# A change to a kernel

A Trainium2 kernel in Tile. Each change is traced through the code before it is run; then its result is given, and at the end why.

## The inputs

From the reference program:

~~~python
D_MODEL = 2048
BATCH = 1
SEQ = 512
DEPTH = 1
D_MIX = D_MODEL
D_RWKV = D_MIX // 2
RWKV_HEAD = 64
RWKV_HEADS = D_RWKV // RWKV_HEAD
D_POOL = D_MIX - D_RWKV
POOL_WINDOWS = (2, 4, 8, 16)
N_POOL_GROUPS = len(POOL_WINDOWS)
POOL_GROUP = D_POOL // N_POOL_GROUPS
DECAY_LORA = max(32, int(round(1.8 * D_RWKV ** 0.5 / 32)) * 32)
AAA_LORA = max(32, int(round(1.8 * D_RWKV ** 0.5 / 32)) * 32)
GATE_LORA = max(32, int(round(0.6 * D_RWKV ** 0.8 / 32)) * 32)
RWKV_SPLITS = (D_RWKV, 2 * D_RWKV, 3 * D_RWKV, 3 * D_RWKV + DECAY_LORA, 3 * D_RWKV + DECAY_LORA + AAA_LORA)
N_RWKV_COLS = 3 * D_RWKV + DECAY_LORA + AAA_LORA + GATE_LORA
D_IN = N_RWKV_COLS + D_POOL
D_FF = ((8 * D_MODEL // 3 + 255) // 256) * 256
CONV_WIDTH = 3
N_MOD = 6
RMS_EPS = 1e-6
GN_EPS = 64e-5
L2_EPS = 1e-12
kernel_name = 'hymba_rwkv7_pool_convffn_adaln'
_drawn_inputs = setup_inputs
def setup_inputs(seed: int = 0) -> dict:
    key = jax.random.key(seed)
    ks = jax.random.split(key, 27)
    L = DEPTH
    def nrm(k, shape, scale):
        return jax.random.normal(k, shape, jnp.float32) * scale
    ratio = jnp.arange(D_RWKV, dtype=jnp.float32) / (D_RWKV - 1)
    w0 = (-7.0 + 5.0 * ratio ** 0.85 + 0.5)[None, :] + nrm(ks[5], (L, D_RWKV), 0.1)
    return {
        'x': nrm(ks[0], (BATCH, SEQ, D_MODEL), 1.0),
        'c': nrm(ks[1], (BATCH, D_MODEL), 1.0),
        'w_ada': nrm(ks[2], (L, D_MODEL, N_MOD * D_MODEL), D_MODEL ** -0.5),
        'b_ada': nrm(ks[3], (L, N_MOD * D_MODEL), 0.01),
        'norm1_g': 1.0 + nrm(ks[4], (L, D_MODEL), 0.05),
        'w_in': nrm(ks[6], (L, D_MODEL, D_IN), D_MODEL ** -0.5),
        'mu_shift': jax.random.uniform(ks[7], (L, N_RWKV_COLS), jnp.float32),
        'w0': w0,
        'w2': nrm(ks[8], (L, DECAY_LORA, D_RWKV), 0.5 * DECAY_LORA ** -0.5),
        'a0': nrm(ks[9], (L, D_RWKV), 0.1),
        'a2': nrm(ks[10], (L, AAA_LORA, D_RWKV), AAA_LORA ** -0.5),
        'g2': nrm(ks[11], (L, GATE_LORA, D_RWKV), GATE_LORA ** -0.5),
        'k_k': 0.85 + nrm(ks[12], (L, D_RWKV), 0.05),
        'k_a': 1.0 + nrm(ks[13], (L, D_RWKV), 0.05),
        'r_k': nrm(ks[14], (L, RWKV_HEADS, RWKV_HEAD), 0.1),
        'ln_x_w': 1.0 + nrm(ks[15], (L, D_RWKV), 0.05),
        'ln_x_b': nrm(ks[16], (L, D_RWKV), 0.01),
        'pool_w': nrm(ks[17], (L, N_POOL_GROUPS, POOL_GROUP, POOL_GROUP), POOL_GROUP ** -0.5),
        'pool_b': nrm(ks[18], (L, N_POOL_GROUPS, POOL_GROUP), 0.01),
        'pool_scale': 1.0 + nrm(ks[19], (L, D_POOL), 0.05),
        'w_out': nrm(ks[20], (L, D_MIX, D_MODEL), D_MIX ** -0.5),
        'norm2_g': 1.0 + nrm(ks[21], (L, D_MODEL), 0.05),
        'w_up': nrm(ks[22], (L, D_MODEL, 2 * D_FF), D_MODEL ** -0.5),
        'conv_w': nrm(ks[23], (L, CONV_WIDTH, 2 * D_FF), CONV_WIDTH ** -0.5),
        'conv_b': nrm(ks[24], (L, 2 * D_FF), 0.01),
        'w_down': nrm(ks[25], (L, D_FF, D_MODEL), D_FF ** -0.5),
        'norm_f_g': 1.0 + nrm(ks[26], (D_MODEL,), 0.05),
    }
def setup_inputs(seed=0):
    import zlib
    import numpy as np
    out = dict(_drawn_inputs(seed))
    spreads = {}
    factors = {'b_ada': 3.512,
     'w2': 2.745,
     'a0': 5.366,
     'ln_x_w': 4.883,
     'ln_x_b': 46.041,
     'pool_b': 8.0,
     'pool_scale': 2.686,
     'conv_b': 8.0}
    for name, (base, spread) in spreads.items():
        noise = np.random.default_rng([zlib.crc32(name.encode()), seed]).standard_normal(out[name].shape)
        drawn = base * np.exp(spread * noise) if base else spread * noise
        out[name] = jnp.asarray(drawn.astype(out[name].dtype))
    for name, factor in factors.items():
        out[name] = (out[name] * factor).astype(out[name].dtype)
    return out
~~~

## The kernel

This version passes the check below. Parts that the changes do not touch are left out, as marked.

~~~python
from contextlib import ExitStack
import numpy as np
import concourse.bass as bass
import concourse.tile as tile
from concourse import mybir
from concourse._compat import with_exitstack
F32 = mybir.dt.float32
F32R = mybir.dt.float32r
BF16 = mybir.dt.bfloat16
AF = mybir.ActivationFunctionType
ALU = mybir.AluOpType
PSUM = bass.MemoryType.PSUM
P = 128
T = 512
D = 2048
KT = D // P
# ... lines 17 to 22 stand in the diff
COLS = {}
_n = 0
for _name, _w in (
    ("b_ada", 96), ("n1", 16), ("n2", 16), ("nf", 16), ("mu", 27), ("w0", 8), ("a0", 8),
    ("kk", 8), ("ka", 8), ("rk", 8), ("lnw", 8), ("lnb", 8), ("pb", 8), ("psc", 8),
    ("cw", 264), ("cb", 88),
):
    COLS[_name] = _n
    _n += _w
NCOL = _n
WIN_ORDER = ["T0", "T1", "T2", "r0", "k0", "v0", "u0", "u1"]
for _p in range(1, NP):
# ... lines 35 to 37 left out
def block_kernel(ctx, tc, a, out, stop=None, dbg=None):
    nc = tc.nc
    V, S, G, PE = nc.vector, nc.scalar, nc.gpsimd, nc.tensor
    cp = ctx.enter_context(tc.tile_pool(name="const", bufs=1))
    actp = ctx.enter_context(tc.tile_pool(name="act", bufs=1))
    wp = ctx.enter_context(tc.tile_pool(name="wts", bufs=2))
    vec = cp.tile([P, NCOL], F32, tag="vec", name="vec")
    nc.sync.dma_start(vec, a["vec"][:, :])
# ... lines 46 to 62 stand in the diff
        return vec[:, COLS[name] + lo : COLS[name] + hi]
    eps = cp.tile([P, 3], F32, tag="eps", name="eps")
    nc.gpsimd.memset(eps[:, 0:1], 1e-6)
    nc.gpsimd.memset(eps[:, 1:2], 64e-5)
    nc.gpsimd.memset(eps[:, 2:3], 0.0)
    drv = cp.tile([P, 27 + 8 + 8], F32, tag="drv", name="drv")
    V.tensor_scalar(drv[:, 0:27], cols("mu", 0, 27), -1.0, 1.0, op0=ALU.mult, op1=ALU.add)
    V.tensor_scalar(drv[:, 27:35], cols("ka", 0, 8), -1.0, 1.0, op0=ALU.mult, op1=ALU.add)
    V.tensor_mul(drv[:, 35:43], cols("pb", 0, 8), cols("psc", 0, 8))
    mod = cp.tile([P, 96], F32, tag="mod", name="mod")
    gsc1 = cp.tile([P, KT], F32, tag="gsc1", name="gsc1")
# ... lines 74 to 91 stand in the diff
        lo = actp.tile([P, T], F32R, tag=f"al{k}", name=f"al{k}")
        V.tensor_tensor(lo, src, hi[:, :].bitcast(F32), op=ALU.subtract)
        return hi, lo
    def rms_scale(pool, pss):
        std = pool.tile([P, T], F32, tag="std", name="std", bufs=1)
        S.activation(std, pss, AF.Sqrt, bias=eps[:, 0:1], scale=1.0 / D)
        rstd = pool.tile([P, T], F32, tag="rstd", name="rstd", bufs=1)
        V.reciprocal(rstd, std)
        return rstd
    mixd = [tc.dram_tile([P, T], F32, name=f"mixd{i}") for i in range(16)]
    first = {}
    p0ctx = ExitStack()
# ... lines 104 to 110 stand in the diff
            xt = p0.tile([P, 2, T], F32, tag=f"x{i}", name=f"x{i}")
            nc.sync.dma_start(xt, a["xT"][:, 2 * i : 2 * i + 2, :])
            xs += [xt[:, 0, :], xt[:, 1, :]]
        with tc.tile_pool(name="ps00", bufs=1, space=PSUM) as ps00:
            pst = ps00.tile([P, T], F32, tag="st", name="pst")
            for k in range(KT):
                sq = p0.tile([P, T], F32, tag="sq", name="sq", bufs=2)
                S.activation(sq, xs[k], AF.Square)
                PE.matmul(pst, ones, sq, start=k == 0, stop=k == KT - 1)
            rstd = rms_scale(p0, pst)
        ps0ctx = ExitStack()
        ps0 = ps0ctx.enter_context(tc.tile_pool(name="ps0", bufs=1, space=PSUM))
        pf = [ps0.tile([P, T], F32, tag=f"pf{i}", name=f"pf{i}") for i in range(8)]
        H = []
        for k in range(KT):
            for part in (1, 0):
                j = part * 16 + k
                wa = p0.tile([P, D], F32, tag="wa", name="wa", bufs=4)
                nc.sync.dma_start(wa, a["ada1"][j, :, :])
                jk = p0.tile([P, D], BF16, tag="jk", name="jk", bufs=1)
                V.scalar_tensor_tensor(jk, wa, 1.0, cb, op0=ALU.mult, op1=ALU.mult,
                                       accum_out=mod[:, j : j + 1])
            V.scalar_tensor_tensor(gsc1[:, k : k + 1], mod[:, 16 + k : 17 + k], b1p[:, k : k + 1],
                                   col("n1", k), op0=ALU.add, op1=ALU.mult)
            V.tensor_add(mod[:, k : k + 1], mod[:, k : k + 1], col("b_ada", k))
            V.tensor_mul(xs[k], xs[k], rstd)
# ... lines 137 to 146 stand in the diff
        if True:
            def shift(ps, m, dst):
                S.activation(dst, ps, AF.Copy, scale=drv[:, m : m + 1])
# ... lines 150 to 156 stand in the diff
            xg1 = ra.tile([P, T], F32, tag="xg1", name="xg1")
            shift(pf[1], 25, xg1)
            S.activation(xg1, xg1, AF.Sigmoid)
# ... lines 160 to 171 stand in the diff
            ps0ctx.close()
    def pool_group(gi):
        win = WINS[gi]
        zs = []
        for i in range(2):
            cur = upad[i]
            lo = 1
# ... lines 179 to 185 stand in the diff
                lo += step
                nb += 1
            z = ring("z")
            V.scalar_tensor_tensor(z, cur[:, 16:], 1.0 / win, upad[i][:, 16:], op0=ALU.mult, op1=ALU.subtract)
            V.tensor_mul(z[:, 0:win], cur[:, 16 : 16 + win], prec[:, 0:win])
# ... lines 191 to 247 stand in the diff
        cs = ra.tile([P, NC, 129], F32, tag="sg", name="cs", bufs=2)
        V.tensor_tensor_scan(cs[:, :, :].rearrange("p c t -> p (c t)"), scanm[:, :, :].rearrange("p c t -> p (c t)"),
                             sg[:, :, :].rearrange("p c t -> p (c t)"), 0.0, op0=ALU.mult, op1=ALU.add)
        mid = ra.tile([P, NC, 1], F32, tag="mid", name="mid", bufs=2)
        V.tensor_copy(mid, cs[:, :, 64:65])
        V.tensor_sub(cs, cs, mid[:, :, :].to_broadcast([P, NC, 129]))
        ep = ra.tile([P, NC, 129], F32, tag="ep", name="ep")
# ... lines 255 to 318 stand in the diff
        for s in range(14, -1, -1):
            n = 15 - s
            pv = prod[:, 0 : n * n].rearrange("p (j t) -> p j t", j=n)
            V.tensor_tensor(
                pv,
                nl[:, s : s + 1, s + 1 : 16].to_broadcast([64, n, n]),
                xyl[:, 1, s + 1 : 16, s + 1 : 16].rearrange("p t j -> p j t"),
                op=ALU.mult,
# ... lines 327 to 404 stand in the diff
                    if c:
                        V.scalar_tensor_tensor(o, pc[HS[h], 256:320], f[HS[h]], sf[HS[h], HS[h]], op0=ALU.mult, op1=ALU.add)
# ... lines 407 to 480 stand in the diff
        if acc is None:
            acc = rb.tile([P, T], F32, tag="acc", name="acc")
            S.activation(acc, src, AF.Square)
        else:
            t = rb.tile([P, T], F32, tag="t0", name="sqx", bufs=2)
            S.activation(t, src, AF.Square)
            V.tensor_add(acc, acc, t)
        return acc
    acc = None
    for fg in range(4):
        pss = [psb() for _ in range(4)]
# ... lines 492 to 510 stand in the diff
    H = []
    for k in range(KT):
        t = rb.tile([P, T], F32, tag="t0", name="h2", bufs=2)
        V.tensor_mul(t, x2[k], rstd)
        S.activation(t, t, AF.Identity, bias=mod[:, 48 + k : 49 + k], scale=gsc2[:, k : k + 1])
        H.append(split_act(k, t))
    if stop == "B":
# ... lines 518 to 529 stand in the diff
        S.activation(y, ps, AF.Identity, bias=col("cb", j), scale=col("cw", 176 + j))
        V.scalar_tensor_tensor(y[:, 1:T], ps[:, 0 : T - 1], col("cw", 88 + j), y[:, 1:T], op0=ALU.mult, op1=ALU.add)
        V.scalar_tensor_tensor(y[:, 2:T], ps[:, 0 : T - 2], col("cw", j), y[:, 2:T], op0=ALU.mult, op1=ALU.add)
        return y
    j0 = 0
    acc = None
    for gi, gn in enumerate(GROUPS):
        A = []
        for jj in range(gn):
            j = j0 + jj
            yv = conv(up_tile(2 * j), j, "t0")
            yg = conv(up_tile(2 * j + 1), 44 + j, "t1")
            S.activation(yg, yg, AF.Silu)
            V.tensor_mul(yv, yv, yg)
            hi = rb.tile([P, T], F32R, tag=f"fh{jj}", name="fh")
            S.copy(hi, yv)
# ... lines 546 to 558 stand in the diff
        j0 += gn
    pst = psb()
    PE.matmul(pst, ones, acc, start=True, stop=True)
    rstd = rms_scale(rb, pst)
    for k in range(KT):
        V.scalar_tensor_tensor(x2[k], x2[k], col("nf", k), rstd, op0=ALU.mult, op1=ALU.mult)
        nc.sync.dma_start(out[:, k, :], x2[k])
def pack(x, c, w_ada, b_ada, norm1_g, w_in, mu_shift, w0, w2, a0, a2, g2, k_k, k_a, r_k, ln_x_w, ln_x_b,
         pool_w, pool_b, pool_scale, w_out, norm2_g, w_up, conv_w, conv_b, w_down, norm_f_g):
    f = np.float32
    A = lambda t: np.asarray(t, f)
    C = np.ascontiguousarray
    o = {}
    def tall(v):
        return A(v).reshape(-1, P).T
    vec = np.zeros((P, NCOL), f)
# ... lines 575 to 577 left out
    put("b_ada", b_ada[0]); put("n1", norm1_g[0]); put("n2", norm2_g[0]); put("nf", norm_f_g)
    mu = np.zeros(27 * P, f)
    mu[: 3360] = A(mu_shift[0])
    put("mu", mu)
    put("w0", w0[0]); put("a0", a0[0]); put("kk", k_k[0]); put("ka", k_a[0]); put("rk", A(r_k[0]).reshape(-1))
    put("lnw", ln_x_w[0]); put("lnb", ln_x_b[0]); put("pb", A(pool_b[0]).reshape(-1)); put("psc", pool_scale[0])
    put("cw", A(conv_w[0]).reshape(-1)); put("cb", conv_b[0])
    o["vec"] = vec
    o["c"] = A(c)
# ... lines 587 to 593 stand in the diff
        for i, n in enumerate("rkv"):
            starts[f"{n}{p}"] = i * 1024 + p * P
        starts[f"u{p}"] = 3360 + p * P
    blk = np.zeros((35, KT, P, P), f)
    for i, n in enumerate(WIN_ORDER):
        w = 32 if n == "T2" else P
        blk[i, :, :, :w] = wi[:, starts[n] : starts[n] + w].reshape(KT, P, w)
    o["win0"] = C(blk[:8].transpose(1, 2, 0, 3)).reshape(KT, P, 8 * P)
    o["win1"] = C(blk[8:].transpose(0, 2, 1, 3)).reshape(27, P, KT * P)
    def ftiles(w):
        k, n = w.shape
        return C(w.reshape(k // P, P, n // P, P).transpose(2, 1, 0, 3)).reshape(n // P, P, k)
    o["wout"] = ftiles(A(w_out[0]))
    wu = A(w_up[0]).reshape(D, 2, NF, P).transpose(0, 2, 1, 3).reshape(D, 88 * P)
    o["wup"] = ftiles(wu)
    o["wdn"] = ftiles(A(w_down[0]))
    lora = np.zeros((NP, P, 3, P), f)
    lora[:, 0:64, 0, :] = A(w2[0]).reshape(64, NP, P).transpose(1, 0, 2)
    lora[:, 64:128, 0, :] = A(a2[0]).reshape(64, NP, P).transpose(1, 0, 2)
    lora[:, :, 1, :] = A(g2[0])[:128].reshape(P, NP, P).transpose(1, 0, 2)
    lora[:, 0:32, 2, :] = A(g2[0])[128:].reshape(32, NP, P).transpose(1, 0, 2)
    o["lora"] = lora
    o["poolw"] = C(A(pool_w[0]).reshape(4, 2, P, 256).transpose(0, 2, 1, 3))
    i = np.arange(P)
    eye = np.eye(P, dtype=f)
    bo = (i[:, None] // 64 == i[None] // 64).astype(f)
    o["cmat"] = C(np.stack([eye, bo, bo / f(64), eye - bo / f(64), np.ones((P, P), f)], 1))
    lt = (i[:, None] < i[None]).astype(f)
# ... lines 622 to 629 stand in the diff
    o["prec"] = C(np.broadcast_to(1.0 / np.arange(1, 17, dtype=f), (P, 16)))
    return o
def kernel(**inputs):
    import concourse.bacc as bacc
    from concourse.bass_utils import run_bass_kernel_spmd
    arrays = pack(**inputs)
    nc = bacc.Bacc("TRN2", target_bir_lowering=False, num_devices=1)
    args = {
# ... lines 638 to 640 left out
    out = nc.dram_tensor("out", (P, KT, T), F32, kind="ExternalOutput").ap()
# ... lines 642 to 645 left out
    return np.ascontiguousarray(y.transpose(1, 0, 2).reshape(D, T).T.reshape(1, T, D))
~~~

## The check

Each version is built for the chip and then run in the instruction-level simulator with its race detector on. The run must end, and the outputs must be finite and agree with the reference within bounds. A version can fail by a data race, a semaphore race, a deadlock, NaN or inf, wrong values, a read of memory that it has not written, or a refusal by the build. The simulator fills memory that was never written with NaN and refuses most reads of bytes that still belong to an earlier tile. Tile gives a tile its slot at its first write; tiles of one tag take their slots in the order in which the code first writes them, while other ready work may be reordered; a deadlock over slots is found when the kernel is built. The race detector takes semaphore waits and drains, with what follows from them, as order. Queue order serves between TensorE's matmuls and transposes, except in the row-tile case below; on another engine it does not order a compute instruction's write after an earlier compute instruction's read, whatever the distance. It also counts as data races, when nothing orders them, two engines on one PSUM bank and 32-partition quadrant, reads included; two matmuls from different row tiles of one tiling mode into one bank and quadrant; and two Pool instructions in which different Q7 cores both read or both write the same 16 partitions, the cores being counted from each operand's start partition. A wait on an engine's compute instruction covers its earlier compute instructions. Most reads of SBUF or PSUM bytes last written under another tensor's name are refused, padding included.

## Change 1, to the kernel above

~~~diff
--- before.py
+++ after.py
@@ -17,6 +17,7 @@
 NF = 44
 NP = 8
 NC = 4
+WC = 512
 Q = float(np.exp(-0.5))
 WINS = (2, 4, 8, 16)
 GROUPS = (8, 8, 8, 8, 8, 4)
@@ -46,17 +47,17 @@
     cmat = cp.tile([P, 5, P], F32, tag="cmat", name="cmat")
     nc.sync.dma_start(cmat, a["cmat"][:, :, :])
     ident, bones, bmean, cent, ones = (cmat[:, i, :] for i in range(5))
-    mask4 = cp.tile([P, 4, P], F32, tag="mask4", name="mask4")
-    nc.gpsimd.dma_start(mask4, a["mask4"][:, :, :])
+    masks = cp.tile([P, 4, P], F32, tag="masks", name="masks")
+    nc.sync.dma_start(masks, a["mask4"][:, :, :])
     mlev = cp.tile([P, 2, 64], F32, tag="mlev", name="mlev")
-    nc.gpsimd.dma_start(mlev, a["mlev"][:, :, :])
+    nc.sync.dma_start(mlev, a["mlev"][:, :, :])
     scanm = cp.tile([P, NC, 129], F32, tag="scanm", name="scanm")
     nc.gpsimd.memset(scanm, 1.0)
     nc.gpsimd.memset(scanm[:, :, 0:1], 0.0)
     lanei = cp.tile([64, 16, 16], F32, tag="lanei", name="lanei")
-    nc.gpsimd.dma_start(lanei, a["lanei"][:, :, :])
+    nc.sync.dma_start(lanei, a["lanei"][:, :, :])
     prec = cp.tile([P, 16], F32, tag="prec", name="prec")
-    nc.gpsimd.dma_start(prec, a["prec"][:, :])
+    nc.sync.dma_start(prec, a["prec"][:, :])
     def col(name, i):
         return vec[:, COLS[name] + i : COLS[name] + i + 1]
     def cols(name, lo, hi):
@@ -74,18 +75,26 @@
     gsc2 = cp.tile([P, KT], F32, tag="gsc2", name="gsc2")
     b1p = cp.tile([P, KT], F32, tag="b1p", name="b1p")
     V.tensor_scalar_add(b1p, cols("b_ada", 16, 32), 1.0)
-    def split_weights(src, n):
-        raw = wp.tile([P, 1024], F32, tag="wraw", name="wraw", bufs=3)
-        nc.sync.dma_start(raw[:, :n], src)
-        hi = wp.tile([P, 1024], F32R, tag="whi", name="whi")
-        S.copy(hi[:, :n], raw[:, :n])
-        lo = wp.tile([P, 1024], F32R, tag="wlo", name="wlo")
-        V.tensor_tensor(lo[:, :n], raw[:, :n], hi[:, :n].bitcast(F32), op=ALU.subtract)
+    def split_weights(src):
+        raw = wp.tile([P, WC], F32, tag="wraw", name="wraw", bufs=4)
+        nc.sync.dma_start(raw, src)
+        hi = wp.tile([P, WC], F32R, tag="whi", name="whi", bufs=3)
+        S.copy(hi, raw)
+        lo = wp.tile([P, WC], F32R, tag="wlo", name="wlo", bufs=3)
+        V.tensor_tensor(lo, raw, hi[:, :].bitcast(F32), op=ALU.subtract)
         return hi, lo
     def mm3(ps, wh, wl, xh, xl, start, stop):
         PE.matmul(ps, wh, xh, start=start, stop=False)
         PE.matmul(ps, wh, xl, start=False, stop=False)
         PE.matmul(ps, wl, xh, start=False, stop=stop)
+    def project(ps, src, acts, start=True, stop=True):
+        n = len(acts)
+        for k0 in range(0, n, WC // P):
+            wh, wl = split_weights(src[:, k0 * P : k0 * P + WC])
+            for kk in range(WC // P):
+                k = k0 + kk
+                sl = slice(kk * P, (kk + 1) * P)
+                mm3(ps, wh[:, sl], wl[:, sl], *acts[k], start=start and k == 0, stop=stop and k == n - 1)
     def split_act(k, src):
         hi = actp.tile([P, T], F32R, tag=f"ah{k}", name=f"ah{k}")
         S.copy(hi, src)
@@ -104,7 +113,7 @@
     p0 = p0ctx.enter_context(tc.tile_pool(name="p0", bufs=1))
     if True:
         cb = p0.tile([P, D], F32, tag="cb", name="cb")
-        nc.gpsimd.dma_start(cb, a["c"][0:1, :].partition_broadcast(P))
+        nc.sync.dma_start(cb, a["c"][0:1, :].partition_broadcast(P))
         S.activation(cb, cb, AF.Silu)
         xs = []
         for i in range(8):
@@ -137,10 +146,11 @@
             h = p0.tile([P, T], F32, tag="h", name="h", bufs=2)
             S.activation(h, xs[k], AF.Identity, bias=mod[:, k : k + 1], scale=gsc1[:, k : k + 1])
             H.append(split_act(k, h))
-            wh, wl = split_weights(a["win0"][k, :, :], 1024)
-            for i in range(8):
-                sl = slice(i * P, (i + 1) * P)
-                mm3(pf[i], wh[:, sl], wl[:, sl], *H[k], start=k == 0, stop=k == KT - 1)
+            for i0 in range(0, 8, WC // P):
+                wh, wl = split_weights(a["win0"][k, :, i0 * P : i0 * P + WC])
+                for ii in range(WC // P):
+                    sl = slice(ii * P, (ii + 1) * P)
+                    mm3(pf[i0 + ii], wh[:, sl], wl[:, sl], *H[k], start=k == 0, stop=k == KT - 1)
         p0ctx.close()
         actx = ExitStack()
         ra = actx.enter_context(tc.tile_pool(name="ra", bufs=1))
@@ -150,7 +160,9 @@
                 V.scalar_tensor_tensor(dst[:, 1:T], ps[:, 0 : T - 1], col("mu", m), dst[:, 1:T],
                                        op0=ALU.mult, op1=ALU.add)
             def ring(name):
-                return ra.tile([P, T], F32, tag="ring", name=name, bufs=9)
+                return ring16(name)[:, 16:]
+            def ring16(name):
+                return ra.tile([P, 16 + T], F32, tag="ring", name=name, bufs=7)
             xwa = ra.tile([P, T], F32, tag="xwa", name="xwa")
             shift(pf[0], 24, xwa)
             S.activation(xwa[0:64, :], xwa[0:64, :], AF.Tanh)
@@ -160,12 +172,14 @@
             xg2 = ra.tile([P, T], F32, tag="xg2", name="xg2")
             shift(pf[2], 26, xg2)
             S.activation(xg2, xg2, AF.Sigmoid)
-            rkv = []
+            def vtile(name):
+                return ra.tile([P, T], F32, tag="v", name=name, bufs=2)
+            rkv0 = []
             for i, m in ((3, 0), (4, 8), (5, 16)):
-                t = ring("rkv")
+                t = vtile("v") if i == 5 else ring("rkv")
                 shift(pf[i], m, t)
-                rkv.append(t)
-            upad = [ra.tile([P, 16 + T], F32, tag=f"upad{i}", name=f"upad{i}") for i in range(2)]
+                rkv0.append(t)
+            upad = [ring16("upad") for i in range(2)]
             for i in range(2):
                 nc.gpsimd.memset(upad[i][:, 0:16], 0.0)
                 S.copy(upad[i][:, 16:], pf[6 + i])
@@ -179,7 +193,7 @@
             step = 1
             nb = 0
             while step < win:
-                nxt = ra.tile([P, 16 + T], F32, tag=f"sw{nb % 2}", name="sw")
+                nxt = ring16("sw")
                 V.tensor_add(nxt[:, lo:], cur[:, lo:], cur[:, lo - step : 16 + T - step])
                 cur = nxt
                 step *= 2
@@ -191,57 +205,71 @@
             V.tensor_sub(z[:, 0:win], z[:, 0:win], upad[i][:, 16 : 16 + win])
             zs.append(z)
         pw = ra.tile([P, 2, 256], F32, tag="pw", name="pw")
-        nc.gpsimd.dma_start(pw, a["poolw"][gi, :, :, :])
+        nc.sync.dma_start(pw, a["poolw"][gi, :, :, :])
         for d in range(2):
-            ps = rwtile()
+            ps = atile()
             for i in range(2):
                 PE.matmul(ps, pw[:, i, d * P : (d + 1) * P], zs[i], start=i == 0, stop=i == 1)
             j = gi * 2 + d
             mx = ring("mxp")
             S.activation(mx, ps, AF.Identity, bias=drv[:, 35 + j : 36 + j], scale=col("psc", j))
-            nc.gpsimd.dma_start(mixd[8 + j], mx)
+            nc.sync.dma_start(mixd[8 + j], mx)
     psctx = ExitStack()
     psa = psctx.enter_context(tc.tile_pool(name="psa", bufs=1, space=PSUM))
     def mmtile():
         return psa.tile([P, T], F32, tag="mm", name="mm", bufs=2)
-    def rwtile():
-        return psa.tile([P, T], F32, tag="rw", name="rw", bufs=2)
+    def atile():
+        return psa.tile([P, T], F32, tag="pa", name="pa", bufs=2)
+    def btile():
+        return psa.tile([P, T], F32, tag="pb", name="pb", bufs=2)
+    def ctile(tag):
+        return psa.tile([P, T], F32, tag=tag, name=tag)
     def win_tile(fi):
         ps = mmtile()
-        for half in range(2):
-            wh, wl = split_weights(a["win1"][fi - 8, :, half * 1024 : (half + 1) * 1024], 1024)
-            for kk in range(8):
-                k = half * 8 + kk
-                sl = slice(kk * P, (kk + 1) * P)
-                mm3(ps, wh[:, sl], wl[:, sl], *H[k], start=k == 0, stop=k == KT - 1)
+        project(ps, a["win1"][fi - 8, :, :], H)
         return ps
     sbd = [ra.tile([P, P], F32, tag=f"sbd{i}", name=f"sbd{i}") for i in range(2)]
     for t in sbd:
-        nc.gpsimd.memset(t, 0.0)
+        G.memset(t, 0.0)
+    xy = ra.tile([P, 2, 8, 64], F32, tag="xy", name="xy")
+    G.memset(xy, 0.0)
+    dxz = [tc.dram_tile([32, 2, 32, 32], F32, name=f"dxz{i}") for i in range(2)]
+    for i in range(2):
+        nc.sync.dma_start(dxz[i][:, :, :, :].rearrange("l w i j -> (l w i j)").rearrange("(p n) -> p n", p=P),
+                          xy[:, :, :, 0:32])
     cq = [None]
-    modq = ra.tile([P, 4, 64], F32, tag="modq", name="modq")
-    def ada_rest(n0, n1):
+    modq = ra.tile([P, 4, 16], F32, tag="modq", name="modq")
+    def ada_gate1(n0, n1):
         for n in range(n0, n1):
-            kq, j = divmod(n, 64)
+            kq, j = divmod(n, 16)
             if j == 0:
                 cq[0] = ra.tile([P, T], F32, tag="cq", name="cq")
-                nc.gpsimd.dma_start(cq[0], a["c"][0:1, kq * T : (kq + 1) * T].partition_broadcast(P))
+                nc.sync.dma_start(cq[0], a["c"][0:1, kq * T : (kq + 1) * T].partition_broadcast(P))
                 S.activation(cq[0], cq[0], AF.Silu)
-            wa = ra.tile([P, T], F32, tag="war", name="war", bufs=3)
-            nc.gpsimd.dma_start(wa, a["ada2"][kq, j, :, :])
+            wa = ra.tile([P, T], F32, tag="war", name="war", bufs=2)
+            nc.sync.dma_start(wa, a["ada2"][kq, j, :, :])
             jk = ra.tile([P, T], BF16, tag="jkr", name="jkr")
             V.scalar_tensor_tensor(jk, wa, 1.0, cq[0], op0=ALU.mult, op1=ALU.mult,
                                    accum_out=modq[:, kq, j : j + 1])
-    def pair(p, rkv):
+    HS = (slice(0, 64), slice(64, 128))
+    BS = tuple(slice(32 * b, 32 * b + 32) for b in range(4))
+    def ch(t):
+        return t[:, :].rearrange("p (c t) -> p c t", c=NC)
+    def r8(t, n=64):
+        return t[:, 0 : 8 * n].rearrange("p (s j) -> p s j", s=8)
+    class Pair:
+        pass
+    def stage_a(p, rkv):
+        q = Pair()
         r, k, v = rkv
-        lw = ra.tile([P, 3, P], F32, tag="lw", name="lw", bufs=2)
-        nc.gpsimd.dma_start(lw, a["lora"][p, :, :, :])
-        psw = rwtile()
+        lw = q.lw = ra.tile([P, 3, P], F32, tag="lw", name="lw", bufs=2)
+        nc.sync.dma_start(lw, a["lora"][p, :, :, :])
+        psw = atile()
         PE.matmul(psw, lw[0:64, 0, :], xwa[0:64, :], start=True, stop=True)
         sg = ra.tile([P, NC, 129], F32, tag="sg", name="sg", bufs=2)
-        nc.gpsimd.memset(sg[:, :, 0:1], 0.0)
-        S.activation(sg[:, :, 1:129], psw[:, :].rearrange("p (c t) -> p c t", c=NC), AF.Sigmoid, bias=col("w0", p))
-        psal = rwtile()
+        G.memset(sg[:, :, 0:1], 0.0)
+        S.activation(sg[:, :, 1:129], ch(psw), AF.Sigmoid, bias=col("w0", p))
+        psal = atile()
         PE.matmul(psal, lw[64:128, 0, :], xwa[64:128, :], start=True, stop=True)
         al = ring("al")
         S.activation(al, psal, AF.Sigmoid, bias=col("a0", p))
@@ -255,64 +283,37 @@
         S.activation(ep, cs, AF.Exp, scale=-Q)
         em = ra.tile([P, NC, 129], F32, tag="em", name="em")
         S.activation(em, cs, AF.Exp, scale=Q)
-        fdec = ra.tile([P, NC - 1, 1], F32, tag="fdec", name="fdec", bufs=2)
+        fdec = q.fdec = ra.tile([P, NC - 1, 1], F32, tag="fdec", name="fdec", bufs=2)
         V.tensor_mul(fdec, ep[:, 0 : NC - 1, 128:129], em[:, 1:NC, 0:1])
-        def ch(t):
-            return t[:, :].rearrange("p (c t) -> p c t", c=NC)
         sq = ring("sq")
         S.activation(sq, k, AF.Square, scale=col("kk", p))
-        psn = rwtile()
+        psn = atile()
         PE.matmul(psn, bones, sq, start=True, stop=True)
         inv = ring("inv")
         V.tensor_scalar_max(inv, psn, 1e-24)
         S.activation(inv, inv, AF.Ln)
         S.activation(inv, inv, AF.Exp, scale=-0.5)
-        kk = ring("kkn")
-        V.scalar_tensor_tensor(kk, k, col("kk", p), inv, op0=ALU.mult, op1=ALU.mult)
-        k2 = ring("k2")
-        S.activation(k2, al, AF.Identity, bias=drv[:, 27 + p : 28 + p], scale=col("ka", p))
-        V.tensor_mul(k2, k2, k)
-        ar = ra.tile([P, NC, 2, P], F32, tag="ar", name="ar")
-        V.scalar_tensor_tensor(ar[:, :, 0, :], ch(kk), -1.0, ep[:, :, 0:128], op0=ALU.mult, op1=ALU.mult)
-        V.tensor_mul(ar[:, :, 1, :], ch(r), ep[:, :, 1:129])
-        bt = ring("bt")
-        V.tensor_mul(bt, kk, al)
+        V.scalar_tensor_tensor(inv, k, col("kk", p), inv, op0=ALU.mult, op1=ALU.mult)
+        ar = q.ar = ra.tile([P, NC, 2, P], F32, tag="ar", name="ar", bufs=2)
+        V.scalar_tensor_tensor(ar[:, :, 0, :], ch(inv), -1.0, ep[:, :, 0:128], op0=ALU.mult, op1=ALU.mult)
+        bt = q.bt = ra.tile([P, T], F32, tag="bt", name="bt", bufs=2)
+        V.tensor_mul(bt, inv, al)
         V.tensor_mul(ch(bt), ch(bt), em[:, :, 1:129])
-        kt = ring("kt")
-        V.tensor_mul(ch(kt), ch(k2), em[:, :, 1:129])
-        rk = ring("rk")
-        V.scalar_tensor_tensor(rk, r, col("rk", p), k2, op0=ALU.mult, op1=ALU.mult)
-        psb = rwtile()
-        PE.matmul(psb, bones, rk, start=True, stop=True)
-        bv = ra.tile([P, T], F32, tag="bv", name="bv")
-        V.tensor_mul(bv, psb, v)
-        tok = []
-        for nm, src in (("vT", v), ("bT", bt), ("kT", kt)):
-            pst = rwtile()
+        nt = q.nt = ra.tile([P, 8, P], F32, tag="nt", name="nt", bufs=2)
+        ntv = nt[:, :, :].rearrange("p (c h) t -> p h c t", h=2)
+        for h in range(2):
+            ps = atile()
             for c in range(NC):
-                PE.transpose(pst[:, c * P : (c + 1) * P], src[:, c * P : (c + 1) * P], ident)
-            t = ra.tile([P, NC, P], F32, tag=nm, name=nm)
-            S.copy(t, pst[:, :].rearrange("p (c t) -> p c t", c=NC))
-            tok.append(t)
-        vT, bT, kT = tok
-        nt = ra.tile([P, 8, P], F32, tag="nt", name="nt")
-        L = []
-        for c in range(NC):
-            lc = ra.tile([P, 2, 3, P], F32, tag=f"L{c}", name=f"L{c}")
-            for h in range(2):
-                hs = slice(64 * h, 64 * h + 64)
-                ps = psa.tile([P, 4, P], F32, tag="sys", name="sys", bufs=2)
-                PE.matmul(ps[:, 0:2, :], bt[hs, c * P : (c + 1) * P], ar[hs, c, :, :], start=True, stop=True)
-                PE.matmul(ps[:, 2:4, :], kt[hs, c * P : (c + 1) * P], ar[hs, c, :, :], start=True, stop=True)
-                V.tensor_mul(nt[:, 2 * c + h, :], ps[:, 0, :], mask4[:, 0, :])
-                V.tensor_mul(lc[:, h, :, :], ps[:, 1:4, :], mask4[:, 1:4, :])
-            L.append(lc)
-        dn = tc.dram_tile([8, 16, 8, 16], F32, name=f"dn{p}")
-        for b in range(8):
-            nc.gpsimd.dma_start(dn[b, :, :, :], nt[16 * b : 16 * b + 16, :, 16 * b : 16 * b + 16])
+                PE.matmul(ps[:, c * P : (c + 1) * P], bt[HS[h], c * P : (c + 1) * P], ar[HS[h], c, 0, :],
+                          start=True, stop=True)
+            V.tensor_mul(ntv[:, h, :, :], ch(ps), masks[:, 0:1, :].to_broadcast([P, NC, P]))
+        dn = tc.dram_tile([32, 32, 32], F32, name=f"dn{p}")
+        for b in range(4):
+            nc.sync.dma_start(dn[8 * b : 8 * b + 8, :, :].rearrange("s i j -> i s j"), nt[BS[b], :, BS[b]])
         nl = ra.tile([64, 16, 16], F32, tag="nl", name="nl")
-        for b in range(8):
-            nc.gpsimd.dma_start(nl[8 * b : 8 * b + 8, :, :], dn[b, :, :, :].rearrange("i s j -> s i j"))
+        for e in range(2):
+            es = slice(16 * e, 16 * e + 16)
+            nc.sync.dma_start(nl[32 * e : 32 * e + 32, :, :], dn[0:32, es, es])
         xyl = ra.tile([64, 2, 16, 16], F32, tag="xyl", name="xyl")
         V.tensor_copy(xyl[:, 1, :, :], lanei)
         prod = ra.tile([64, 256], F32, tag="prod", name="prod")
@@ -327,78 +328,120 @@
             )
             V.tensor_reduce(xyl[:, 1, s, s + 1 : 16], pv, axis=mybir.AxisListType.X, op=ALU.add)
         V.tensor_copy(xyl[:, 0, :, :], xyl[:, 1, :, :].rearrange("p i j -> p j i"))
-        dx = tc.dram_tile([64, 2, 16, 16], F32, name=f"dx{p}")
-        nc.gpsimd.dma_start(dx, xyl)
-        xy = ra.tile([P, 2, 8, 64], F32, tag="xy", name="xy")
-        nc.gpsimd.memset(xy, 0.0)
-        for b in range(8):
+        dx = dxz[p % 2]
+        for e in range(2):
+            es = slice(16 * e, 16 * e + 16)
             for w in range(2):
-                o = 16 * (b % 4)
-                nc.gpsimd.dma_start(xy[16 * b : 16 * b + 16, w, :, o : o + 16],
-                                    dx[8 * b : 8 * b + 8, w, :, :].rearrange("s i j -> i s j"))
+                nc.sync.dma_start(dx[:, w, es, es], xyl[32 * e : 32 * e + 32, w, :, :])
+        x4 = q.x4 = ra.tile([P, 8, 2, 32], F32, tag="x4", name="x4")
+        for b in range(4):
+            nc.sync.dma_start(x4[BS[b], :, :, :], dx[8 * b : 8 * b + 8, :, :, :].rearrange("s w i j -> i s w j"))
+        V.tensor_mul(ar[:, :, 1, :], ch(r), ep[:, :, 1:129])
+        k2 = ring("k2")
+        S.activation(k2, al, AF.Identity, bias=drv[:, 27 + p : 28 + p], scale=col("ka", p))
+        V.tensor_mul(k2, k2, k)
+        kt = q.kt = ra.tile([P, T], F32, tag="kt", name="kt", bufs=2)
+        V.tensor_mul(ch(kt), ch(k2), em[:, :, 1:129])
+        V.scalar_tensor_tensor(k2, r, col("rk", p), k2, op0=ALU.mult, op1=ALU.mult)
+        psb = atile()
+        PE.matmul(psb, bones, k2, start=True, stop=True)
+        bv = q.bv = ra.tile([P, T], F32, tag="bv", name="bv", bufs=2)
+        V.tensor_mul(bv, psb, v)
+        q.v = v
+        return q
+    def stage_b(p, q):
+        nt, x4 = q.nt, q.x4
+        X, Y = x4[:, :, 0, :], x4[:, :, 1, :]
+        pT = btile()
+        for s in range(8):
+            for b in range(4):
+                PE.matmul(pT[BS[b], s * 32 : s * 32 + 32], nt[BS[b], s, BS[b]], X[BS[b], s, :], start=True, stop=True,
+                          tile_position=(32 * b, 32 * b))
+        Tm = ra.tile([P, 8, 32], F32, tag="Tm", name="Tm4")
+        V.tensor_mul(Tm, r8(pT, 32), mlev[:, 0:1, 0:32].to_broadcast([P, 8, 32]))
+        pX = btile()
+        for w in range(2):
+            for s in range(8):
+                o = 256 * w + s * 32
+                for b in range(4):
+                    l, r_ = (Y, Tm) if w == 0 else (Tm, Y)
+                    PE.matmul(pX[BS[b], o : o + 32], l[BS[b], s, :], r_[BS[b], s, :], start=True, stop=True,
+                              tile_position=(32 * b, 32 * b))
+        for b in range(4):
+            o = 32 * (b % 2)
+            V.tensor_add(xy[BS[b], :, :, o : o + 32], x4[BS[b]].rearrange("p s w j -> p w s j"),
+                         pX[BS[b], :].rearrange("p (w s j) -> p w s j", w=2, s=8))
         X, Y = xy[:, 0, :, :], xy[:, 1, :, :]
-        y2 = ra.tile([P, 8, 64], F32, tag="y2", name="y2")
-        HS = (slice(0, 64), slice(64, 128))
-        def r8(t):
-            return t[:, :].rearrange("p (s j) -> p s j", s=8)
-        for lev in range(2):
-            pT = rwtile()
-            for s in range(8):
-                for h in range(2):
-                    PE.matmul(pT[HS[h], s * 64 : s * 64 + 64], nt[HS[h], s, HS[h]], X[HS[h], s, :], start=True, stop=True)
-            Tm = ra.tile([P, 8, 64], F32, tag="Tm", name="Tm")
-            V.tensor_mul(Tm, r8(pT), mlev[:, lev : lev + 1, :].to_broadcast([P, 8, 64]))
-            pX = rwtile()
-            for s in range(8):
-                for h in range(2):
-                    PE.matmul(pX[HS[h], s * 64 : s * 64 + 64], Y[HS[h], s, :], Tm[HS[h], s, :], start=True, stop=True)
-            pY = rwtile()
-            for s in range(8):
-                for h in range(2):
-                    PE.matmul(pY[HS[h], s * 64 : s * 64 + 64], Tm[HS[h], s, :], Y[HS[h], s, :], start=True, stop=True)
-            V.tensor_add(X, X, r8(pX))
-            if lev == 0:
-                V.tensor_add(Y, Y, r8(pY))
-            else:
-                V.tensor_add(Y[0:64], Y[0:64], r8(pY)[0:64])
-                V.tensor_add(y2[64:128], Y[64:128], r8(pY)[64:128])
-        pT = rwtile()
+        pT = btile()
         for s in range(8):
-            PE.matmul(pT[64:128, s * 64 : s * 64 + 64], nt[0:64, s, 64:128], X[0:64, s, :], start=True, stop=True)
+            for h in range(2):
+                PE.matmul(pT[HS[h], s * 64 : s * 64 + 64], nt[HS[h], s, HS[h]], X[HS[h], s, :], start=True, stop=True)
+        Tm = ra.tile([P, 8, 64], F32, tag="Tm", name="Tm")
+        V.tensor_mul(Tm, r8(pT), mlev[:, 1:2, :].to_broadcast([P, 8, 64]))
+        pX = btile()
+        for s in range(8):
+            PE.matmul(pX[0:64, s * 64 : s * 64 + 64], Y[0:64, s, :], Tm[0:64, s, :], start=True, stop=True)
+        pY = btile()
+        for s in range(8):
+            for h in range(2):
+                PE.matmul(pY[HS[h], s * 64 : s * 64 + 64], Tm[HS[h], s, :], Y[HS[h], s, :], start=True, stop=True)
+        x5 = ra.tile([64, 8, 64], F32, tag="x5", name="x5")
+        V.tensor_add(x5, X[0:64], r8(pX)[0:64])
+        y1 = q.y1 = ra.tile([64, 8, 64], F32, tag="y1", name="y1")
+        y2 = q.y2 = ra.tile([P, 8, 64], F32, tag="y2", name="y2")
+        V.tensor_add(y2[64:128], Y[64:128], r8(pY)[64:128])
+        V.tensor_add(y1, Y[0:64], r8(pY)[0:64])
+        pT = btile()
+        for s in range(8):
+            PE.matmul(pT[64:128, s * 64 : s * 64 + 64], nt[0:64, s, 64:128], x5[:, s, :], start=True, stop=True)
         Tm = ra.tile([P, 8, 64], F32, tag="Tm", name="Tm6")
         S.copy(Tm[64:128], r8(pT)[64:128])
-        pY = rwtile()
+        pY = btile()
         for s in range(8):
             PE.matmul(pY[0:64, s * 64 : s * 64 + 64], Tm[64:128, s, :], y2[64:128, s, :], start=True, stop=True)
         S.copy(y2[0:64], r8(pY)[0:64])
-        py = psa.tile([P, T], F32, tag="y", name="py")
+    def stage_c(p, q):
+        ar, bt, kt, v, y1, y2 = q.ar, q.bt, q.kt, q.v, q.y1, q.y2
+        py = ctile("y")
         st = None
         for c in range(NC):
-            pc = psa.tile([P, T], F32, tag="ch", name="pc")
+            cl = slice(c * P, (c + 1) * P)
+            pst = btile()
+            for i, src in enumerate((v, bt, kt)):
+                PE.transpose(pst[:, i * P : (i + 1) * P], src[:, cl], ident)
+            tok = ra.tile([P, 3, P], F32, tag="tok", name="tok", bufs=2)
+            S.copy(tok, pst[:, 0 : 3 * P].rearrange("p (i t) -> p i t", i=3))
+            lc = ra.tile([P, 2, 3, P], F32, tag="L", name="L", bufs=2)
+            for h in range(2):
+                ps = btile()
+                PE.matmul(ps[:, 0:128], bt[HS[h], cl], ar[HS[h], c, 1, :], start=True, stop=True)
+                PE.matmul(ps[:, 128:384], kt[HS[h], cl], ar[HS[h], c, :, :], start=True, stop=True)
+                V.tensor_mul(lc[:, h, :, :], ps[:, 0:384].rearrange("p (i t) -> p i t", i=3), masks[:, 1:4, :])
+            pc = ctile("ch")
             for m in range(2):
                 ms = slice(64 * m, 64 * m + 64)
                 if c:
                     PE.matmul(pc[ms, 0:128], ar[:, c, 0, ms], st, start=True, stop=False)
                 for h in range(2):
-                    o = pc[ms, 64 * h : 64 * h + 64]
-                    PE.matmul(o, L[c][:, h, 1, ms], vT[:, c, HS[h]], start=c == 0, stop=c == 0 or h == 1)
+                    PE.matmul(pc[ms, 64 * h : 64 * h + 64], lc[:, h, 1, ms], tok[:, 0, HS[h]], start=c == 0,
+                              stop=c == 0 or h == 1)
             R = ra.tile([P, P], F32, tag="R", name="R", bufs=2)
             S.copy(R, pc[:, 0:128])
             for h in range(2):
                 s = 2 * c + h
-                PE.matmul(pc[0:64, 128 + 64 * h : 192 + 64 * h], Y[0:64, s, :], R[0:64, HS[h]], start=True, stop=True)
+                PE.matmul(pc[0:64, 128 + 64 * h : 192 + 64 * h], y1[:, s, :], R[0:64, HS[h]], start=True, stop=True)
                 PE.matmul(pc[64:128, 128 + 64 * h : 192 + 64 * h], y2[:, s, :], R[:, HS[h]], start=True, stop=True)
             U = ra.tile([P, P], F32, tag="U", name="U", bufs=2)
             V.tensor_copy(U, pc[:, 128:256])
             if c < NC - 1:
                 for h in range(2):
                     o = pc[HS[h], 256:320]
-                    PE.matmul(o, kT[:, c, HS[h]], vT[:, c, HS[h]], start=True, stop=False)
-                    PE.matmul(o, bT[:, c, HS[h]], U[:, HS[h]], start=False, stop=True)
+                    PE.matmul(o, tok[:, 2, HS[h]], tok[:, 0, HS[h]], start=True, stop=False)
+                    PE.matmul(o, tok[:, 1, HS[h]], U[:, HS[h]], start=False, stop=True)
                 sn = sbd[c % 2]
-                f = fdec[:, c, :]
+                f = q.fdec[:, c, :]
                 if c:
-                    sf = ra.tile([P, P], F32, tag="sf", name="sf", bufs=2)
+                    sf = ra.tile([P, P], F32, tag="sf", name="sf")
                     S.activation(sf, st, AF.Copy, scale=f)
                 for h in range(2):
                     o = sn[HS[h], HS[h]]
@@ -407,74 +450,104 @@
                     else:
                         V.tensor_scalar_mul(o, pc[HS[h], 256:320], f[HS[h]])
             for h in range(2):
-                o = py[HS[h], c * P : (c + 1) * P]
+                o = py[HS[h], cl]
                 if c:
                     PE.matmul(o, st[HS[h], HS[h]], ar[HS[h], c, 1, :], start=True, stop=False)
-                PE.matmul(o, vT[:, c, HS[h]], L[c][:, h, 2, :], start=c == 0, stop=False)
-                PE.matmul(o, U[:, HS[h]], L[c][:, h, 0, :], start=False, stop=True)
+                PE.matmul(o, tok[:, 0, HS[h]], lc[:, h, 2, :], start=c == 0, stop=False)
+                PE.matmul(o, U[:, HS[h]], lc[:, h, 0, :], start=False, stop=True)
             if c < NC - 1:
                 st = sn
-        y = ring("y")
+        y = ra.tile([P, T], F32, tag="post", name="y", bufs=2)
         S.copy(y, py)
-        pyc = rwtile()
+        pyc = ctile("y")
         PE.matmul(pyc, cent, y, start=True, stop=True)
-        sq = ring("sqy")
+        sq = ra.tile([P, T], F32, tag="post", name="sqy", bufs=2)
         S.activation(sq, pyc, AF.Square)
-        pv = rwtile()
+        pv = ctile("ch")
         PE.matmul(pv, bmean, sq, start=True, stop=True)
-        rs = ring("rs")
+        rs = ra.tile([P, T], F32, tag="post", name="rs", bufs=2)
         S.activation(rs, pv, AF.Ln, bias=eps[:, 1:2])
         S.activation(rs, rs, AF.Exp, scale=-0.5)
         V.tensor_mul(rs, pyc, rs)
         S.activation(rs, rs, AF.Identity, bias=col("lnb", p), scale=col("lnw", p))
-        V.tensor_add(rs, rs, bv)
-        pg = rwtile()
-        PE.matmul(pg, lw[:, 1, :], xg1, start=True, stop=False)
-        PE.matmul(pg, lw[0:32, 2, :], xg2[0:32, :], start=False, stop=True)
+        V.tensor_add(rs, rs, q.bv)
+        pg = ctile("ch")
+        PE.matmul(pg, q.lw[:, 1, :], xg1, start=True, stop=False)
+        PE.matmul(pg, q.lw[0:32, 2, :], xg2[0:32, :], start=False, stop=True)
         V.tensor_mul(rs, rs, pg)
-        nc.gpsimd.dma_start(mixd[p], rs)
-    fi = 8
-    for p in range(NP):
+        nc.sync.dma_start(mixd[p], rs)
+    sp = {}
+    def win_pair(p):
+        for i in range(3):
+            ps = win_tile(8 + 3 * (p - 1) + i)
+            t = ra.tile([P, T], F32, tag="spill", name="spill", bufs=2)
+            shift(ps, 8 * i + p, t)
+            d = tc.dram_tile([P, T], F32, name=f"sp{p}_{i}")
+            nc.sync.dma_start(d, t)
+            sp[p, i] = d
+    def start_pair(p):
         if p:
             rkv = []
             for i in range(3):
-                ps = win_tile(fi)
-                fi += 1
-                t = ring("rkv")
-                shift(ps, 8 * i + p, t)
+                t = vtile("v") if i == 2 else ring("rkv")
+                nc.sync.dma_start(t, sp[p, i])
                 rkv.append(t)
-        pair(p, rkv)
-        ada_rest(32 * p, 32 * p + 32)
-        if p == 0:
-            pool_group(0)
+        else:
+            rkv = rkv0
+        return stage_a(p, rkv)
+    def hp():
+        return tc.high_priority(offset=100000)
+    pool_group(0)
+    with hp():
+        q = start_pair(0)
+        stage_b(0, q)
+    win_pair(1)
+    for p in range(NP):
+        if p + 1 < NP:
+            if p + 2 < NP:
+                win_pair(p + 2)
+            with hp():
+                qn = start_pair(p + 1)
+        with hp():
+            stage_c(p, q)
+            if p + 1 < NP:
+                stage_b(p + 1, qn)
+                q = qn
+        ada_gate1(8 * p, 8 * p + 8)
     for gi in range(1, 4):
         upad = []
         for i in range(2):
-            ps = win_tile(fi)
-            fi += 1
-            u = ra.tile([P, 16 + T], F32, tag=f"upad{i}", name=f"upad{i}")
-            nc.gpsimd.memset(u[:, 0:16], 0.0)
+            ps = win_tile(29 + 2 * (gi - 1) + i)
+            u = ring16("upad")
+            G.memset(u[:, 0:16], 0.0)
             S.copy(u[:, 16:], ps)
             upad.append(u)
         pool_group(gi)
     V.tensor_add(modq[:, 0, :], modq[:, 0, :], modq[:, 1, :])
     V.tensor_add(modq[:, 2, :], modq[:, 2, :], modq[:, 3, :])
     V.tensor_add(modq[:, 0, :], modq[:, 0, :], modq[:, 2, :])
-    V.tensor_add(mod[:, 32:96], modq[:, 0, :], cols("b_ada", 32, 96))
-    V.scalar_tensor_tensor(gsc2, mod[:, 64:80], 1.0, cols("n2", 0, 16), op0=ALU.add, op1=ALU.mult)
+    V.tensor_add(mod[:, 32:48], modq[:, 0, :], cols("b_ada", 32, 48))
     psctx.close()
     actx.close()
     if stop == "A":
         return
     rb = ctx.enter_context(tc.tile_pool(name="rb", bufs=1))
     psm = ctx.enter_context(tc.tile_pool(name="psm", bufs=8, space=PSUM))
+    cb2 = rb.tile([P, D], F32, tag="cb2", name="cb2")
+    nc.sync.dma_start(cb2, a["c"][0:1, :].partition_broadcast(P))
+    S.activation(cb2, cb2, AF.Silu)
+    def ada(j):
+        wa = rb.tile([P, D], F32, tag="wa2", name="wa2", bufs=2)
+        nc.sync.dma_start(wa, a["ada3"][j - 48, :, :])
+        jk = rb.tile([P, D], BF16, tag="jk2", name="jk2")
+        V.scalar_tensor_tensor(jk, wa, 1.0, cb2, op0=ALU.mult, op1=ALU.mult, accum_out=mod[:, j : j + 1])
     def psb():
         return psm.tile([P, T], F32, tag="b", name="b")
     korder = list(range(8, 16)) + list(range(8))
     M = {}
     for k in korder:
         t = rb.tile([P, T], F32, tag="t0", name="mxl", bufs=2)
-        nc.gpsimd.dma_start(t, mixd[k])
+        nc.sync.dma_start(t, mixd[k])
         M[k] = split_act(k, t)
     x2 = []
     def sumsq(acc, src):
@@ -492,19 +565,20 @@
         for half in (1, 0):
             for i in range(4):
                 f = fg * 4 + i
-                wh, wl = split_weights(a["wout"][f, :, half * 1024 : (half + 1) * 1024], 1024)
-                for kk in range(8):
-                    k = half * 8 + kk
-                    sl = slice(kk * P, (kk + 1) * P)
-                    mm3(pss[i], wh[:, sl], wl[:, sl], *M[k], start=k == 8, stop=k == 7)
+                project(pss[i], a["wout"][f, :, half * 1024 : (half + 1) * 1024],
+                        [M[half * 8 + kk] for kk in range(8)], start=half == 1, stop=half == 0)
+            for j in range(4):
+                ada(48 + fg * 8 + (1 - half) * 4 + j)
         for i in range(4):
             f = fg * 4 + i
             xt = rb.tile([P, T], F32, tag="t1", name="xr", bufs=2)
-            nc.gpsimd.dma_start(xt, a["xT"][:, f, :])
+            nc.sync.dma_start(xt, a["xT"][:, f, :])
             t = rb.tile([P, T], F32, tag=f"x2_{f}", name=f"x2_{f}")
             V.scalar_tensor_tensor(t, pss[i], mod[:, 32 + f : 33 + f], xt, op0=ALU.mult, op1=ALU.add)
             x2.append(t)
             acc = sumsq(acc, t)
+    V.tensor_add(mod[:, 48:80], mod[:, 48:80], cols("b_ada", 48, 80))
+    V.scalar_tensor_tensor(gsc2, mod[:, 64:80], 1.0, cols("n2", 0, 16), op0=ALU.add, op1=ALU.mult)
     pst = psb()
     PE.matmul(pst, ones, acc, start=True, stop=True)
     rstd = rms_scale(rb, pst)
@@ -518,12 +592,7 @@
         return
     def up_tile(n):
         ps = psb()
-        for half in range(2):
-            wh, wl = split_weights(a["wup"][n, :, half * 1024 : (half + 1) * 1024], 1024)
-            for kk in range(8):
-                k = half * 8 + kk
-                sl = slice(kk * P, (kk + 1) * P)
-                mm3(ps, wh[:, sl], wl[:, sl], *H[k], start=k == 0, stop=k == KT - 1)
+        project(ps, a["wup"][n, :, :], H)
         return ps
     def conv(ps, j, tag):
         y = rb.tile([P, T], F32, tag=tag, name=tag, bufs=2)
@@ -546,13 +615,15 @@
             lo = rb.tile([P, T], F32R, tag=f"fl{jj}", name="fl")
             V.tensor_tensor(lo, yv, hi[:, :].bitcast(F32), op=ALU.subtract)
             A.append((hi, lo))
+            if gi == 0:
+                ada(80 + 2 * jj)
+                ada(81 + 2 * jj)
+                if jj == gn - 1:
+                    V.tensor_add(mod[:, 80:96], mod[:, 80:96], cols("b_ada", 80, 96))
         last = gi == len(GROUPS) - 1
         for f in range(16):
             ps = psb()
-            wh, wl = split_weights(a["wdn"][f, :, j0 * P : (j0 + gn) * P], gn * P)
-            for jj in range(gn):
-                sl = slice(jj * P, (jj + 1) * P)
-                mm3(ps, wh[:, sl], wl[:, sl], *A[jj], start=jj == 0, stop=jj == gn - 1)
+            project(ps, a["wdn"][f, :, j0 * P : (j0 + gn) * P], A)
             V.scalar_tensor_tensor(x2[f], ps, mod[:, 80 + f : 81 + f], x2[f], op0=ALU.mult, op1=ALU.add)
             if last:
                 acc = sumsq(acc, x2[f])
@@ -587,7 +658,8 @@
     o["xT"] = C(A(x)[0].T.reshape(KT, P, T).transpose(1, 0, 2))
     wa = A(w_ada[0]).T.reshape(96, P, D)
     o["ada1"] = C(wa[:32])
-    o["ada2"] = C(wa[32:].reshape(64, P, 4, T).transpose(2, 0, 1, 3))
+    o["ada2"] = C(wa[32:48].reshape(16, P, 4, T).transpose(2, 0, 1, 3))
+    o["ada3"] = C(wa[48:])
     wi = A(w_in[0])
     starts = {"T0": 3072, "T1": 3200, "T2": 3328}
     for p in range(NP):
@@ -622,8 +694,9 @@
     le = (i[:, None] <= i[None]).astype(f)
     o["mask4"] = C(np.stack([lt, le, lt, le], 1))
     ml = np.zeros((P, 2, 64), f)
-    tt, ss = (i % 64)[:, None], np.arange(64)[None]
+    ss = np.arange(64)[None]
     for n, kb in enumerate((4, 5)):
+        tt = (i % (2 << kb))[:, None]
         ml[:, n] = ((tt >> kb) % 2 == 1) & ((ss >> kb) == (tt >> kb) - 1)
     o["mlev"] = ml
     o["lanei"] = C(np.broadcast_to(np.eye(16, dtype=f), (64, 16, 16)))
~~~

### Trace

1. The diff in order.
   - `WC = 512` is new.
   - `mask4` becomes `masks`; constant loads move from Pool to `nc.sync`.
   - `split_weights` works on 512 columns (wraw 4, whi 3, wlo 3 slots); `project` loops over the chunks.
   - `cb` load moves to sync; the win0 loop is split in two.
   - `ring` becomes a slice of `ring16`, 7 slots of 528 columns, holding upad and sw too; tag `v` (2) is new.
   - `pool_group` uses `atile`; PSUM tags are mm 2, pa 2, pb 2, y 1, ch 1.
   - `xy` is zeroed once; `dxz` are two DRAM tiles; `modq` shrinks to 16 columns.
   - `pair` splits into `stage_a`, `stage_b`, `stage_c`, with 32-row solve tiles.
   - `win_pair` spills to DRAM; `high_priority` surrounds the stages.
   - `ada` fills mod 48..95 in the second half, from `ada3`.
   - `pack` changes ada2, ada3 and mlev.

2. Weights. For win0, i0 = 0 and 4, banks `pf[i0+ii]` cover 0..7. `project(ps, win1[...], H)` has n = 16, k0 = 0, 4, 8, 12; start only at k = 0, stop at 15. For wout, half 1 runs first with start at its k = 0, and half 0 stops at k = 7; each of the four open groups has its own bank. For wdn, n = 8 gives two chunks and n = 4 one. All products are covered once.

3. PSUM count: 2+2+2+1+1 = 8 banks. `ps0ctx.close()` precedes psa. Fits exactly.

4. SBUF, in bytes per partition with 32-byte padding. Const: vec 2400, cmat 2560, masks 2048, mlev 512, scanm 2080, lanei 1024, prec 64, eps 32, drv 192, mod 384, three of 64: 11488. Act: 32×2048 = 65536. Weights: 10×2048 = 20480. Together 97504.
   ra: xwa/xg1/xg2 6144, v 4096, ring 7×2112 = 14784, pw 2048, sbd 1024, xy 4096, cq 2048, modq 256, war 4096, jkr 1024, lw 3072, sg 4160, ep and em 4160, mid and fdec 128, ar 8192, bt 4096, nt 8192, nl 1024, xyl 2048, prod 1024, x4 2048, kt 4096, bv 4096, Tm 2048, x5, y1, y2 6144, tok 3072, L 6144, R and U 2048, sf 512, post 4096, spill 4096: 114112.
   Total 211616. The Trainium skill's SBUF page gives 224 KiB less 16 KiB, which is about 208 KiB, about 212,800 bytes. It fits by about 1,200 bytes.

5. The other two phases. p0: cb 8192, x 32768, sq 4096, std and rstd 4096, wa 32768, jk 4096, h 4096 = 90112. rb: t0, t1 8192, cb2 8192, wa2 16384, jk2 4096, acc 2048, x2 32768, fh/fl 32768, std/rstd 4096 = 108544. Both are under ra.

6. Can the ring run out? Writes in code order: r0, k0, upad0, upad1, then `pool_group(0)` with win 2: sw, z, sw, z, then two mxp. At the second z the live tiles are r0, k0, upad1, z0, sw1, and the new z; upad0 and the first sw have had their last read. A strictly rotating ring would need r0's slot at the eighth tile, and r0 is read only in `stage_a(0)`. Slots come from a free pool, so the first sw's slot serves. `stage_a` holds r, k, al, sq, inv, k2, six at most. In win 16, upad1, z0, two sw and z make five, plus at most upad0. Closed.

7. Other carried tags. At trip p, `start_pair(p+1)` writes v, lw, fdec, ar, bt, kt, bv for p+1 while p's are live: two slots each. nt has two slots too, and `stage_b(p)` has read it by then. p+2's come after `stage_c(p)`. x4 has one slot: `stage_b(p+1)` reads it before `stage_a(p+2)`. y1 and y2: `stage_c(p)` precedes `stage_b(p+1)`. tag post: y, sqy, rs; y's last read, the `cent` matmul, precedes rs. ctile y: py is read by `S.copy(y, py)` before pyc; ch: pv is read by Ln before pg. pb: pX and pY are the only pair live at once. Since code order is feasible for every tag, raised priorities on ready work form no slot cycle.

8. Spills. Before the loop `win_pair(1)`; trip 0: `win_pair(2)`, `start_pair(1)`; trip 5: `win_pair(7)`, `start_pair(6)`; trip 6: `start_pair(7)` with no new spill. Index 8+3(p-1)+i covers 8..28, and pooling starts at 29. Each `sp[p, i]` is written before its load.

9. DRAM routing of diagonal blocks. `dn[8b+s]` receives the 32-block b of system s. `nl[32e+8b+s]` takes rows and columns 16e..16e+15. `xyl` returns to `dx[8b+s, w, es, es]`, and `x4[BS[b], s, w, j]` reads all 32×32. Are the off-diagonal halves written? The initial DMA covers 32·2·32·32 = 65536 elements from `xy[:, :, :, 0:32]`, 128·2·8·32 = 65536, after `G.memset(xy, 0.0)`. Later writes touch only es,es, so zeros persist when `dxz[p % 2]` is reused. The destination view is [128, 512] and the source [128, 2, 8, 32]: equal counts, unequal shapes. Whether the builder compares shapes, no line here tells; the Trainium skill does not say.

10. `stage_b` arithmetic. Mask 0 now uses i % 32: rows 16..31, columns 0..15 of each 32-block, what the old level 0 picked in both halves of a 64-block. w = 0 gives Yᵀ·Tm for X, w = 1 gives Tmᵀ·Y for Y, as before. The add writes xy at o = 0 or 32, leaving the off-diagonal 32-blocks zero. The next level writes x5, y1 and y2[64:128] rather than xy, so those zeros survive for the next pair. y2[0:64] is filled by `S.copy` before use.

11. Row tiles. Tile (32b, 32b) reads rows b and writes quadrant b of pT or pX: no two row tiles share a quadrant. In the 64-row products, HS[h] writes partitions HS[h]. In `stage_a` and `stage_c`, where row half h writes all 128 partitions, each h has its own `atile()` or `btile()`, and a reused bank follows a VectorE read. `pc` and `py` keep their old mixture. Start flags clear bits only where the earlier groups in those quadrants have closed.

12. Operands. The tensor_add of x4 and pX has one PSUM input, partitions start at 32b throughout, and three free dims. `ring` returns a view whose first column is 16, and `ch` rearranges its 512 contiguous columns. The unread 16-column head of a plain ring tile never enters a read; upad's head is memset, and each sw reads from lo-step, 0, 1, 3, 7, just what the previous trip wrote.

13. `stage_a` reordering: inv becomes the normalised k in place; bt and ar half 0 follow. k2 feeds kt before being overwritten by the r product. lc takes masks 1, 2, 3 for bt·r, kt·a, kt·r, matching the old columns.

14. Modulation. n runs 0..63 over (kq, j) in 4×16, matching ada2 (4, 16, P, T). `ada` covers 48..79 over fg, half, j, and bias is added before gsc2 and H. 80..95 are filled in group 0, jj 0..7, with bias before the first down product. The argument dictionary that passes ada3 is left out.

15. No fault found. The riskiest new accesses are the two zeroing DMAs of dxz with unequal view shapes, and the SBUF margin of about 1,200 bytes. The reads of unwritten dx halves are closed by the initial DMA out of the zeroed xy, and bank sharing by separate tiles per row half. The forecast is a pass, with a build refusal as the main alternative.

Verdict before the run: it passes the check (chance of passing: 77 in 100).

### Result

The version passed the check.

## Why change 1 passed

A near version failed with a data race:

~~~text
PsumBankConflict: PSUM bank conflict (core 0): PE WRITE(pa_1157) and the earlier PE WRITE(pa_1157) both use PSUM bank 1, partitions 0-31, and nothing orders them: the earlier instruction is PE instruction #458 and engine PE is only synchronized with PE instructions through #430. PSUM collision: two Tensor Engine matmuls from different row tiles (stationary operands at SBUF partitions 0 and 64, tiling mode 64x128) write the same PSUM bank quadrant (partitions 0-127 and 0-127) without ordering. The PE array runs different row tiles of one tiling mode concurrently; on trn2 this is NRT error 1004 (PSUM_COLLISION) at 4 or more fp32 columns per matmul and silently wrong sums at 1-2 columns.
[cut]
~~~

From that version to this one:

~~~diff
--- before.py
+++ after.py
@@ -301,12 +301,11 @@
         V.tensor_mul(ch(bt), ch(bt), em[:, :, 1:129])
         nt = q.nt = ra.tile([P, 8, P], F32, tag="nt", name="nt", bufs=2)
-        for g in range(2):
+        ntv = nt[:, :, :].rearrange("p (c h) t -> p h c t", h=2)
+        for h in range(2):
             ps = atile()
-            for i in range(4):
-                c, h = 2 * g + i // 2, i % 2
-                PE.matmul(ps[:, i * P : (i + 1) * P], bt[HS[h], c * P : (c + 1) * P], ar[HS[h], c, 0, :],
+            for c in range(NC):
+                PE.matmul(ps[:, c * P : (c + 1) * P], bt[HS[h], c * P : (c + 1) * P], ar[HS[h], c, 0, :],
                           start=True, stop=True)
-            V.tensor_mul(nt[:, 4 * g : 4 * g + 4, :], ps[:, :].rearrange("p (s t) -> p s t", s=4),
-                         masks[:, 0:1, :].to_broadcast([P, 4, P]))
+            V.tensor_mul(ntv[:, h, :, :], ch(ps), masks[:, 0:1, :].to_broadcast([P, NC, P]))
         dn = tc.dram_tile([32, 32, 32], F32, name=f"dn{p}")
         for b in range(4):
@@ -696,6 +695,7 @@
     o["mask4"] = C(np.stack([lt, le, lt, le], 1))
     ml = np.zeros((P, 2, 64), f)
-    tt, ss = (i % 64)[:, None], np.arange(64)[None]
+    ss = np.arange(64)[None]
     for n, kb in enumerate((4, 5)):
+        tt = (i % (2 << kb))[:, None]
         ml[:, n] = ((tt >> kb) % 2 == 1) & ((ss >> kb) == (tt >> kb) - 1)
     o["mlev"] = ml
~~~

The easiest place to break was the product of `bt` and `ar` in `stage_a`. Each matmul takes its stationary operand from `bt[HS[h], ...]`, at SBUF partitions 0 or 64, and writes all 128 PSUM partitions. The rule is in the check's text, the message and the Trainium skill's PSUM page: two row tiles of one tiling mode may not write one bank and quadrant unordered, and queue order does not serve.

The near version looped `c, h = 2 * g + i // 2, i % 2`, so both row tiles wrote one `atile()`. The message reports two PE writes to `pa_1157`, bank 1, with operands at partitions 0 and 64 in mode 64x128. The part shown prints no source line, but in the printed code this product is the only one that put both row tiles into one `atile()`, and the differing hunk changes just that.

This version puts `for h in range(2):` outside and `ps = atile()` inside, so a bank holds one row tile; the strided `ntv` view keeps the 2c+h layout of `nt`. The kernel before the change was protected likewise: a `sys` tile for each h. `stage_c` also takes a `btile()` for each h.

The second hunk repairs the mask. With `i % 64`, partitions 32-63 and 96-127 would have no mask bit in columns 0:32, losing those corrections: likely wrong values, but the message shown for the near version reports only the race.

On a chip. No chip run of this version is shown, and a pass in the simulator leaves that open.

The trace in hindsight. The forecast was right. Step 11 decided it: "each h has its own `atile()` or `btile()`".

Step 11 is false in two details. "HS[h] writes partitions HS[h]" fails for `pT[64:128]`, computed from `nt[0:64]`, and for the last `pY[0:64]`, computed from `Tm[64:128]`; each of those banks holds only one row tile. "a reused bank follows a VectorE read" is too narrow: `psw` and `psal` are read by `S.activation`, and `pst` in `stage_c` by `S.copy`.

The space total recounts to 211616 bytes, about 1,200 below the about 212,800 usable. The result settles step 9's doubt about the DMA view shapes, that the build and simulator accept them, and step 14's reliance on the left-out argument dictionary.

To carry over. When matmuls with 64-row operands are regrouped into shared PSUM tiles, list for each bank the stationary start partition and the output quadrants. Where both row tiles write the same quadrants, give each its own bank.
